# A change to a kernel

A Trainium2 kernel in Tile. Each change is traced through the code before it is run; then its result is given, and at the end why.

## The inputs

From the reference program:

~~~python
D_MODEL = 1024
BATCH = 1
SEQ = 512
DEPTH = 2
GRID_W = 64
CTX_LEN = 256
ATTN_HEAD_DIM = 64
ATTN_HEADS = 8
ATTN_KV_HEADS = 2
ATTN_Q_PER_KV = ATTN_HEADS // ATTN_KV_HEADS
ATTN_WIDTH = ATTN_HEADS * ATTN_HEAD_DIM
ATTN_KV_WIDTH = ATTN_KV_HEADS * ATTN_HEAD_DIM
Q_BLOCK = 128
ROPE_THETA = 10000.0
ROPE_AXIS_DIM = ATTN_HEAD_DIM // 2
GLA_HEADS = 4
GLA_DK = 64
GLA_DV = 128
GLA_K_WIDTH = GLA_HEADS * GLA_DK
GLA_V_WIDTH = GLA_HEADS * GLA_DV
GLA_GATE_RANK = 16
GLA_GATE_TEMP = 16.0
GLA_CHUNK = 64
SGU_GROUPS = 4
SGU_CHUNK = 128
SGU_WIDTH = 512
SGU_GROUP_DIM = SGU_WIDTH // SGU_GROUPS
DEEPNORM_ALPHA = (2 * DEPTH) ** 0.25
DEEPNORM_BETA = (8 * DEPTH) ** -0.25
EPS = 1e-6
SPLIT_SIZES = (
    ATTN_WIDTH, ATTN_KV_WIDTH, ATTN_KV_WIDTH, ATTN_WIDTH,
    GLA_K_WIDTH, GLA_K_WIDTH, GLA_V_WIDTH, GLA_GATE_RANK, GLA_GATE_RANK,
    GLA_V_WIDTH,
    SGU_WIDTH, SGU_WIDTH, SGU_WIDTH,
    D_MODEL, D_MODEL, D_MODEL,
)
PROJ_WIDTH = sum(SPLIT_SIZES)
def setup_inputs(seed: int = 0) -> dict:
    key = jax.random.key(seed)
    ks = iter(jax.random.split(key, 32))
    def nrm(shape, s):
        return jax.random.normal(next(ks), shape, jnp.float32) * s
    L, D = DEPTH, D_MODEL
    return {
        "x": nrm((BATCH, SEQ, D), 1.0),
        "c": nrm((BATCH, D), 1.0),
        "ctx": nrm((BATCH, CTX_LEN, D), 1.0),
        "c_ctx": nrm((D,), 1.0),
        "w_ada": nrm((L, D, 3 * D), 0.5 * D ** -0.5),
        "b_ada": nrm((L, 3 * D), 0.02),
        "w_in": nrm((L, D, PROJ_WIDTH), D ** -0.5),
        "attn_q_norm": 1.0 + nrm((L, ATTN_HEAD_DIM), 0.02),
        "attn_k_norm": 1.0 + nrm((L, ATTN_HEAD_DIM), 0.02),
        "gla_a2_f": nrm((L, GLA_GATE_RANK, GLA_K_WIDTH), GLA_GATE_RANK ** -0.5),
        "gla_ab_f": nrm((L, GLA_K_WIDTH), 0.1),
        "gla_a2_b": nrm((L, GLA_GATE_RANK, GLA_K_WIDTH), GLA_GATE_RANK ** -0.5),
        "gla_ab_b": nrm((L, GLA_K_WIDTH), 0.1),
        "gla_o_norm": 1.0 + nrm((L, GLA_DV), 0.02),
        "sgu_ln_g": 1.0 + nrm((L, SGU_WIDTH), 0.02),
        "sgu_ln_b": nrm((L, SGU_WIDTH), 0.02),
        "sgu_w": nrm((L, SGU_GROUPS, SGU_CHUNK, SGU_CHUNK), SGU_CHUNK ** -0.5),
        "sgu_b": 1.0 + nrm((L, SGU_GROUPS, SGU_CHUNK), 0.02),
        "w_br_attn": nrm((L, ATTN_WIDTH, D), ATTN_WIDTH ** -0.5 * DEEPNORM_BETA),
        "w_br_gla": nrm((L, GLA_V_WIDTH, D), GLA_V_WIDTH ** -0.5 * DEEPNORM_BETA),
        "w_br_sgu": nrm((L, SGU_WIDTH, D), SGU_WIDTH ** -0.5 * DEEPNORM_BETA),
        "w_out": nrm((L, D, D), D ** -0.5 * DEEPNORM_BETA),
        "post_ln_g": 1.0 + nrm((L, D), 0.02),
        "post_ln_b": nrm((L, D), 0.02),
    }
def setup_inputs(seed=0):
    import zlib
    import numpy as np
    out = dict(_drawn_inputs(seed))
    spreads = {}
    factors = {'ctx': 8.0,
     'c_ctx': 8.0,
     'b_ada': 8.0,
     'attn_q_norm': 8.0,
     'attn_k_norm': 8.0,
     'gla_a2_f': 8.0,
     'gla_ab_f': 8.0,
     'gla_a2_b': 8.0,
     'gla_ab_b': 8.0,
     'gla_o_norm': 64.0,
     'sgu_ln_g': 130.654,
     'sgu_ln_b': 119.783,
     'sgu_b': 125.952,
     'w_br_attn': 8.0}
    for name, (base, spread) in spreads.items():
        noise = np.random.default_rng([zlib.crc32(name.encode()), seed]).standard_normal(out[name].shape)
        drawn = base * np.exp(spread * noise) if base else spread * noise
        out[name] = __import__('jax').numpy.asarray(drawn.astype(out[name].dtype))
    for name, factor in factors.items():
        out[name] = (out[name] * factor).astype(out[name].dtype)
    return out
~~~

## The kernel

This version passes the check below. Parts that the changes do not touch are left out, as marked.

~~~python
from contextlib import ExitStack
import numpy as np
import concourse.bass as bass
import concourse.tile as tile
from concourse import mybir
from concourse._compat import with_exitstack
from concourse.masks import make_identity
F32 = mybir.dt.float32
F32R = mybir.dt.float32r
I32 = mybir.dt.int32
AF = mybir.ActivationFunctionType
ALU = mybir.AluOpType
AX = mybir.AxisListType
PSUM = bass.MemoryType.PSUM
NL, NCX, D = 512, 256, 1024
NT = NL + NCX
ALPHA = 4.0 ** 0.25
EPS = 1e-6
C_AQ, C_AK, C_AG = 0, 512, 768
C_GQ, C_GK, C_GV, C_GG = 1280, 1536, 1792, 2336
C_SU, C_SV, C_SG = 2848, 3360, 3872
C_MA, C_MG, C_MS = 4384, 5408, 6432
class Sched:
    LAT = {"PEACT": 197, "PEDVE": 196, "PEPOOL": 224, "ACTPE": 280, "ACTDVE": 140, "ACTPOOL": 172, "DVEPE": 215,
           "DVEACT": 130, "DVEPOOL": 160, "POOLPE": 160, "POOLACT": 120, "POOLDVE": 66}
    TABLE = {"Exp": "e", "Ln": "l", "Silu": "u", "Sigmoid": "g"}
    def __init__(self, nc):
        self.nc = nc
        self.ops = []
        self.tiles = {}
        self.tags = {}
        self.state = {}
        self.masks = {}
        self.bias = 0.0
        self.floor = -1e9
        self.label = "start"
        for n, e in (("PE", nc.tensor), ("ACT", nc.scalar), ("DVE", nc.vector), ("POOL", nc.gpsimd), ("SP", nc.sync)):
            setattr(self, n, _Eng(self, n, e))
    def tile(self, pool, shape, dt, tag, bufs, name, space):
        t = pool.tile(shape, dt, tag=tag, bufs=bufs, name=name)
        row = 1
        for d in shape[1:]:
            row *= d
        key = (space, tag)
        lst = self.tags.setdefault(key, (bufs, []))[1]
        self.tiles[t.tensor.name] = (row, key, len(lst), space)
        lst.append(t.tensor.name)
        return t
    def region(self, ap):
        name = ap.tensor.name
        if name not in self.tiles:
            return None
        row, _, _, space = self.tiles[name]
        p0, f0 = divmod(ap.offset, row)
        dims = ap.ap
        q = 0
        for i in range(p0 // 32, (p0 + dims[0][1] - 1) // 32 + 1):
            q |= 1 << i
        m = self.masks.get(dims[1:])
        if m is None:
            m = 1
            for st, n in reversed(dims[1:]):
                if st:
# ... lines 64 to 67 left out
        m <<= f0
        if space == "PS":
            q, m = 1, 1
        return name, q, m
    def record(self, eng, fn, outs, ins, cost, table=None, dens=0.0):
# ... lines 73 to 76 left out
        for name, q, m in rd:
            names.add(name)
            W, R = self.state.setdefault(name, ([], []))
            psum = self.tiles[name][3] == "PS"
            deps.update(j for j, q2, m2 in (W + R if psum else W) if q & q2 and m & m2)
        for name, q, m in wr:
            names.add(name)
            W, R = self.state.setdefault(name, ([], []))
            deps.update(j for j, q2, m2 in W + R if q & q2 and m & m2)
            W[:] = [x for x in W if x[1] & ~q or x[2] & ~m]
            R[:] = [x for x in R if x[1] & ~q or x[2] & ~m]
            W.append((i, q, m))
        for name, q, m in rd:
            self.state[name][1].append((i, q, m))
# ... lines 91 to 93 left out
    def alt(self, *ways):
        fns, costs = {}, {}
        for p, meth, k in ways:
            real = getattr(p.e, meth)
            outs = [k["out"]]
            ins = [v for q, v in k.items() if isinstance(v, bass.AP) and q != "out"]
            fns[p.n] = lambda real=real, k=k: real(**k)
            costs[p.n] = _cost(p.n, meth, outs, ins, k)
        return self.record(tuple(fns), fns, outs, ins, costs)
    def order(self):
# ... lines 104 to 139 left out
        def missing(i):
            for t in ops[i][3]:
                if t not in have:
                    yield t
        def can(i):
            need = {}
            for t in missing(i):
                k, idx = place[t]
                need.setdefault(k, []).append(idx)
            for k, l in need.items():
                if sorted(l) != list(range(alloc[k], alloc[k] + len(l))) or live[k] + len(l) > self.tags[k][0]:
                    return k
            return None
        def push(i):
            k = can(i)
            if k is not None:
                parked.setdefault(k, []).append(i)
                return
            for e in ops[i][0] if isinstance(ops[i][0], tuple) else (ops[i][0],):
                heapq.heappush(later[e], (at[i], i))
        def unpark(k):
            for i in parked.pop(k, []):
                push(i)
# ... lines 163 to 166 left out
        while done < n:
            best = None
            for e in engs:
                L, R = later[e], ready[e]
# ... lines 171 to 185 left out
            R, L = ready[e], later[e]
# ... lines 187 to 294 left out
    SWITCH = 400.0
    AHEAD = 5000.0
    TICK, COLS, WARM = 10240 / 3, 3060.0, 5500.0
    def issue(self):
        for i in self.order():
            fn = self.ops[i][1]
            (fn[self.gone[i]] if isinstance(fn, dict) else fn)()
            yield i
class _Eng:
    def __init__(self, sched, name, eng):
        self.s, self.n, self.e = sched, name, eng
    def __getattr__(self, meth):
        real = getattr(self.e, meth)
        s, n = self.s, self.n
        def call(*a, **k):
            aps = [x for x in a if isinstance(x, bass.AP)]
            outs, ins = [], []
            if "out" in k:
                outs.append(k["out"])
            else:
                outs.append(aps.pop(0))
            if isinstance(k.get("accum_out"), bass.AP):
                outs.append(k["accum_out"])
            ins = aps + [v for q, v in k.items() if isinstance(v, bass.AP) and q not in ("out", "accum_out")]
            return s.record(n, lambda: real(*a, **k), outs, ins, _cost(n, meth, outs, ins, k), _table(n, k), _dens(n, ins, k))
        return call
def _dens(n, ins, k):
    if n != "PE":
        return 0.0
    d = ins[0].ap[0][1] / 128.0
    return 0.7 * d if "tile_position" in k else d
def _table(n, k):
    f = str(k.get("func", "")).split(".")[-1]
    return Sched.TABLE.get(f) if n == "ACT" else None
def _cost(n, meth, outs, ins, k):
    o = outs[0]
    sz = 1
    for _, c in o.ap[1:]:
        sz *= c
    if n == "PE":
        if meth == "transpose":
            return 56.0 if ins[0].dtype == F32R else 109.0
        m = 1
        for _, c in ins[0].ap[1:]:
            m *= c
        if ins[0].dtype == F32R:
            return max(sz / 2.4 + 2.5, 0.84 * m)
        if "tile_position" in k:
            return 17.0 + 0.4 * sz
        return max(4 * sz / 2.4, 1.68 * m) + 4
    ptr = sum(isinstance(k.get(q), bass.AP) for q in ("scale", "bias", "scalar", "scalar1", "scalar2"))
    if n == "ACT":
        return 0.8333 * sz + (50 if str(ins[0].space).endswith(bass.MemoryType.PSUM) else 93) + 94.0 * ptr + (93.0 if len(outs) > 1 else 0)
    if n == "DVE":
        psum = any(str(x.space).endswith(bass.MemoryType.PSUM) for x in ins + outs)
        if meth == "reciprocal":
            return 8 * sz / 0.96 + 60
        if meth == "tensor_reduce" or meth == "bn_stats":
            sz = 1
            for _, c in ins[0].ap[1:]:
                sz *= c
        if meth in ("tensor_copy", "tensor_scalar", "memset") and not psum:
            return (sz / 2 + 64) / 0.96 + 62.0 * ptr
        return (sz + 64) / 0.96 + 62.0 * ptr
    if n == "POOL":
        if k.get("op") == ALU.pow:
            return 165.0 * sz + 300
        if meth == "tensor_tensor":
            return 2.08 * sz + 115
        if meth == "scalar_tensor_tensor":
            return 1.4 * sz + 95
        if meth == "memset":
            return 0.5 * sz + 50
        return 3.4 * sz + 150
    b = 4
    for _, c in o.ap:
        b *= c
    return b / 335.0
@with_exitstack
def kernel_body(ctx: ExitStack, tc: tile.TileContext, A, out, dbg=None):
    nc = tc.nc
    sc = Sched(nc)
    ACT, DVE, POOL, PE, SP = sc.ACT, sc.DVE, sc.POOL, sc.PE, sc.SP
    const = ctx.enter_context(tc.tile_pool(name="const", bufs=1))
    sb = ctx.enter_context(tc.tile_pool(name="sb", bufs=1))
    psp = ctx.enter_context(tc.tile_pool(name="psp", bufs=1, space=PSUM))
    dram = ctx.enter_context(tc.tile_pool(name="dram", bufs=1, space=bass.MemoryType.DRAM))
    BUFS = {"hl": 2, "hc": 2, "raw": 3, "hi": 5, "lo": 5, "S3": 8, "F3": 3, "Q2": 4, "sm": 6, "sg": 4, "sf": 4, "pas": 2}
    def T(tag, shape, dt=F32, name=None):
        return sc.tile(sb, shape, dt, tag, BUFS.get(tag, 1), name or tag, "SB")
    def PS(tag, shape, dt=F32):
        return sc.tile(psp, shape, dt, tag, 2, tag, "PS")
    def lab(x):
        sc.label = x
    def C(shape, dt=F32, name=None):
        return sc.tile(const, shape, dt, "c_" + name, 1, name, "SB")
    def dump(key, ap):
        if dbg is not None and key in dbg:
            SP.dma_start(out=dbg[key], in_=ap)
    def act(out, in_, func=AF.Copy, **kw):
        return ACT.activation(out=out, in_=in_, func=func, **kw)
    def tt(eng, out, in0, in1, op):
        return eng.tensor_tensor(out=out, in0=in0, in1=in1, op=op)
    def ts(eng, out, in0, s1, op0, s2=None, op1=None):
        if op1 is None:
            return eng.tensor_scalar(out=out, in0=in0, scalar1=s1, scalar2=None, op0=op0)
        return eng.tensor_scalar(out=out, in0=in0, scalar1=s1, scalar2=s2, op0=op0, op1=op1)
    def stt(eng, out, in0, s, in1, op0, op1):
        return eng.scalar_tensor_tensor(out=out, in0=in0, scalar=s, in1=in1, op0=op0, op1=op1)
    def f(ap):
        return ap.bitcast(F32)
    ident = C([128, 128], F32, name="ident")
    POOL.memset(ident, 0.0)
    POOL.affine_select(out=ident, in_=ident, pattern=[[-1, 128]], compare_op=ALU.not_equal, fill=1.0, base=0, channel_multiplier=1)
    identr = C([128, 128], F32R, name="identr")
    DVE.tensor_copy(identr, ident)
    mhalf = C([128, 16], F32, name="mhalf")
    POOL.memset(mhalf, -0.5)
    one = C([128, 1], F32, name="one")
    POOL.memset(one, 1.0)
    pk = C([128, 68], F32, name="pk")
    SP.dma_start(out=pk, in_=A["pk"])
    ccr, sel = pk[:, 0:16].rearrange("p (j k) -> p j k", j=2), pk[:, 16:20]
    bcols = [pk[:, 20:44], pk[:, 44:68]]
    masks = C([128, 6, 32], F32, name="masks")
    scv = C([128, 8, 32], F32, name="scv")
    def rsqrt_(dst, src, n, scale, eps=EPS):
        ts(POOL, dst, src, scale, ALU.mult, eps, ALU.add)
        tt(POOL, dst, dst, mhalf[:, 0:n], ALU.pow)
    def tta(out, in0, in1, op):
        k = dict(out=out, in0=in0, in1=in1, op=op)
        return sc.alt((DVE, "tensor_tensor", k), (POOL, "tensor_tensor", k))
    def split(hi, lo, src):
        act(hi, src)
        tta(lo, src, f(hi), ALU.subtract)
    def evac(out, in_):
        sc.bias -= EV
        sc.alt((ACT, "activation", dict(out=out, in_=in_, func=AF.Copy)), (DVE, "tensor_copy", dict(out=out, in_=in_)))
        sc.bias += EV
    def D_(name, shape):
        t = dram.tile(shape, F32, name=name)
        n = 1
        for d in shape:
            n *= d
        sc.tiles[t.tensor.name] = (n, ("DR", name), 0, "DR")
        sc.tags[("DR", name)] = (1, [t.tensor.name])
        return t
    CUT = 672
    FILL, GPROJ, EV = 8000.0, 4000.0, 20000.0
    WB = 20000.0
    def wgroup(src, nkb, c0, n):
        tiles = []
        for q in range(nkb // 2):
            if True:
                sc.bias -= WB
                raw = T("raw", [128, 2, n])
                SP.dma_start(
                    out=raw, in_=src[q * 256:(q + 1) * 256, c0:c0 + n].rearrange("(k p) n -> p k n", p=128)
                )
                hi = T("hi", [128, 2, n], F32R)
                lo = T("lo", [128, 2, n], F32R)
                split(hi, lo, raw)
                sc.bias += WB
            tiles += [(hi[:, 0], lo[:, 0]), (hi[:, 1], lo[:, 1])]
        return tiles
    def mm3(ps, L, R, first, last):
        PE.matmul(ps, L[0], R[0], start=first, stop=False)
        PE.matmul(ps, L[0], R[1], start=False, stop=False)
        PE.matmul(ps, L[1], R[0], start=False, stop=last)
    def cm(wt, o, m, X, seg, tag="p"):
        n = SEG[seg][0]
        ps = PS(tag, [128, n])[0:m]
        nk = len(wt)
        for k in range(nk):
            W = (wt[k][0][:, o:o + m], wt[k][1][:, o:o + m])
            mm3(ps, W, (X[seg][0](k), X[seg][1](k)) if callable(X[seg][0]) else (X[seg][0][:, k, :], X[seg][1][:, k, :]), k == 0, k == nk - 1)
        return ps
    def tm(wt, o, n, X, t, tag="p"):
        seg, off = ("c", t * 128) if t < 2 else ("l", (t - 2) * 128)
        ps = PS(tag, [128, n])
        nk = len(wt)
        for k in range(nk):
            W = (wt[k][0][:, o:o + n], wt[k][1][:, o:o + n])
            mm3(ps, (X[seg][0][:, k, off:off + 128], X[seg][1][:, k, off:off + 128]), W, k == 0, k == nk - 1)
        return ps
    SEG = {"l": (NL, NCX), "c": (NCX, 0)}
    def sl(seg):
        return slice(SEG[seg][1], SEG[seg][1] + SEG[seg][0])
    def ada_step(l, ca, cb, R, tag=("S3",) * 4):
        if len(tag) == 4:
            w = []
            for j, c in enumerate((ca, cb)):
                for h in range(2):
                    t = T(tag[2 * j + h], [128, 4, 128], name="wada")
                    SP.dma_start(out=t, in_=A["w_ada"][l, 512 * h:512 * h + 512, c:c + 128].rearrange("(k p) n -> p k n", p=128))
                    w.append(t)
        else:
            t = T(tag, [128, 2, 8, 128], name="wada")
            for i, c in enumerate((ca, cb)):
                SP.dma_start(out=t[:, i], in_=A["w_ada"][l, :, c:c + 128].rearrange("(k p) n -> p k n", p=128))
            w = [t[:, j // 2, 4 * (j % 2):4 * (j % 2) + 4] for j in range(4)]
        ps = PS("pt", [128, 128])
        for kk in range(4):
            for j in range(4):
                PE.matmul(ps[32 * j:32 * j + 32, :], scv[:, kk + 4 * (j % 2), :], w[j][:, kk, :],
                          start=(kk == 0), stop=(kk == 3), tile_position=(0, 32 * j))
        act(R, ps)
    def ada_col(l, kb, svec, bcol, tag=("S3",) * 4):
        R = T("Q2", [128, 128], name="R")
        ada_step(l, kb * 128, 1024 + kb * 128, R, tag)
        ps = PS("pt", [128, 4])
        PE.matmul(ps, R, sel, start=True, stop=True)
        ts(DVE, svec[:, kb, 0:2], ps[:, 0:2], bcol[:, kb:kb + 1], ALU.add)
        ts(DVE, svec[:, kb, 2:4], ps[:, 2:4], bcol[:, 8 + kb:9 + kb], ALU.add, 1.0, ALU.add)
    def ada_gate_rows(l, i, Rg):
        ada_step(l, 2048 + 256 * i, 2048 + 256 * i + 128, Rg[:, i])
    def ada_gate(Rg, gate, gb, selg):
        for i in range(4):
            ps = PS("pt", [128, 2, 2, 128])
            for st in range(2):
                for ab in range(2):
                    PE.matmul(ps[:, st, ab, :], selg[:, 2 * ab + st, :], Rg[:, i], start=True, stop=True)
            tt(DVE, gate[:, :, 256 * i:256 * i + 256], ps.rearrange("p s a n -> p s (a n)"),
               gb[:, 256 * i:256 * i + 256].unsqueeze(1).to_broadcast([128, 2, 256]), ALU.add)
    DVE.memset(scv, 0.0)
    act(scv[:, :, 0:2], ccr.rearrange("p j k -> p k j"), AF.Silu)
    x1d = D_("x1d", [NL, D])
    svecs = [C([128, 8, 4], F32, name=f"svec{l}") for l in range(2)]
    def new_h(l):
        X = {}
        for seg, tag in (("l", "hl"), ("c", "hc")):
            X[seg] = (T(tag, [128, 8, SEG[seg][0]], F32R, name=f"h{seg}h"), T(tag, [128, 8, SEG[seg][0]], F32R, name=f"h{seg}l"))
        return X
    def layer(l, X, start=None):
        full = l == 0
        segs = ["l", "c"] if full else ["l"]
        lat_t = [2, 3, 4, 5]
        all_t = [2, 3, 4, 5, 0, 1]
        q_t = all_t if full else lat_t
        NQ = NT if full else NL
        q0 = 0 if full else NCX
        def qs_(seg):
            s = sl(seg)
            return slice(s.start - q0, s.stop - q0)
        def qtile(t):
            return slice(t * 128 - q0, t * 128 - q0 + 128)
# ... lines 541 to 543 left out
        SP.dma_start(out=pkl, in_=A["pkl"][l])
# ... lines 545 to 547 left out
        pgc = pkl[:, 133:149].rearrange("p (w k) -> p w k", w=2)
        rope = [T("S3", [128, 2, 4, 64], name=f"rope{i}") for i in range(3)]
        SP.dma_start(out=rope[0], in_=A["rope"])
        for w in range(2):
            for cs in range(2):
                tta(rope[1 + w][:, cs], rope[0][:, cs], nrm[:, w].unsqueeze(1).to_broadcast([128, 4, 64]), ALU.mult)
        a2r = T("Q2", [128, 2, 256], name="a2r")
        SP.dma_start(out=a2r, in_=A["a2"][l])
        a2s = T("a2s", [128, 2, 256], F32R, name="a2s")
# ... lines 557 to 563 left out
        V = T("V", [128, 6, 2, 2, 64], F32R, name="V")
        kraw = T("S3", [128, 6, 2, 64], name="kraw")
        def ev_kv(ps, t):
            act(kraw[:, t], ps[:, 0:128].rearrange("p (h d) -> p h d", h=2))
            pv = ps[:, 128:256].rearrange("p (h d) -> p h d", h=2)
            act(V[:, t, :, 0, :], pv)
            tt(DVE, V[:, t, :, 1, :], pv, f(V[:, t, :, 0, :]), ALU.subtract)
# ... lines 571 to 653 left out
        for w, c0 in ((0, C_GK), (1, C_GQ)):
# ... lines 655 to 666 left out
        sc.bias += FILL
        def keep_cm(c0, name):
            d = D_(f"{name}{l}", [4, 128, NQ])
            for hf in range(2):
                wt = wgroup(w_in, 8, c0 + 256 * hf, 256)
                for b in range(2):
                    g = T("F3", [128, NQ], name="keep")
                    for seg in segs:
                        evac(g[:, qs_(seg)], cm(wt, 128 * b, 128, X, seg))
                    SP.dma_start(out=d[2 * hf + b], in_=g)
            return d
# ... lines 678 to 693 left out
        def queries(t, g):
            s = T("Q2", [128, 4, 2, 64], F32R, name="qs")
            act(s[:, :, 0], q[:, t, 4 * g:4 * g + 4])
            tta(s[:, :, 1], q[:, t, 4 * g:4 * g + 4], f(s[:, :, 0]), ALU.subtract)
            ps = PS("pt", [128, 4, 128], F32R)
            for h in range(4):
                PE.transpose(ps[:, h], s[:, h].rearrange("p a d -> p (a d)"), identr)
            qt = T("Q2", [128, 4, 128], F32R, name="qT")
            act(qt, f(ps))
            qTs[t, g] = qt
        def scores(t, g, pr):
# ... lines 705 to 708 left out
            if t < 2:
                S = [PS("s", [128, 2, 256])]
                P = [T("S3", [128, 2, 256], name="P")]
                heads = [(S[0][:, hh], P[0][:, hh]) for hh in range(2)]
            else:
                S = [PS("s", [128, 1, nk]) for _ in range(2)]
                P = [T("S3", [128, 1, nk], name="P") for _ in range(2)]
# ... lines 716 to 794 left out
        oT = T("T4", [128, 4, NQ], name="oT")
# ... lines 796 to 798 left out
        for pr in range(2):
# ... lines 800 to 804 left out
            E = [T("S3", [128, NT], name="Ek") for _ in range(2)]
# ... lines 806 to 814 left out
            U = {}
# ... lines 816 to 835 left out
            E = [T("S3", [128, NT], name="Eq") for _ in range(2)]
# ... lines 837 to 845 left out
            for gi in range(2):
# ... lines 847 to 850 left out
                for lv in range(8):
                    if lv == 0:
                        K = qk[:, pr, 0, gsl]
                        Q = qk[:, pr, 1, gsl]
                    else:
                        B, H = 1 << lv, 1 << (lv - 1)
                        nb = 128 // B
                        M = T("S3", [128, 2, ng * 128], name="M")
# ... lines 859 to 867 left out
                        K, Q = M[:, 0], M[:, 1]
# ... lines 869 to 918 left out
        dump(f"oT{l}", oT.rearrange("p a b -> p (a b)"))
        def ysplit(y, th, tl):
            yh = T(th, [128, 4, NQ], F32R, name="yh")
            yl = T(tl, [128, 4, NQ], F32R, name="yl")
            for b in range(4):
                for seg in segs:
                    split(yh[:, b, qs_(seg)], yl[:, b, qs_(seg)], y[:, b, qs_(seg)])
            return {s: (yh[:, :, qs_(s)], yl[:, :, qs_(s)]) for s in segs}
        def gate_mul(c0, y):
            for hf in range(2):
                wt = wgroup(w_in, 8, c0 + 256 * hf, 256)
                for b in range(2):
                    for seg in segs:
                        ps = cm(wt, 128 * b, 128, X, seg)
                        sg = T("F3", [128, NQ], name="sg")[:, 0:SEG[seg][0]]
                        act(sg, ps, AF.Silu)
                        ys = y[:, 2 * hf + b, qs_(seg)]
                        tta(ys, ys, sg, ALU.mult)
        def gate_kept(d, y):
            for b in range(4):
                g = T("S3", [128, NQ], name="kept")
                SP.dma_start(out=g, in_=d[b])
                act(g, g, AF.Silu)
                tta(y[:, b], y[:, b], g, ALU.mult)
# ... lines 943 to 958 left out
        SP.dma_start(out=lg, in_=A["sgu_ln_g"][l].partition_broadcast(128))
        SP.dma_start(out=lb, in_=A["sgu_ln_b"][l].partition_broadcast(128))
        SP.dma_start(out=bs, in_=A["sgu_b"][l].partition_broadcast(128))
        SP.dma_start(out=wsT, in_=A["sgu_wT"][l])
        ymix = T("T1", [128, 4, NQ], name="ymix")
        for t in q_t:
# ... lines 965 to 972 left out
            for g in range(4):
                PE.matmul(ps[:, g], sv[:, t, 128 * g:128 * g + 128], wsT[:, 128 * g:128 * g + 128], start=True, stop=True)
            tt(DVE, ymix[:, :, qtile(t)], ps, bs.rearrange("p (g t) -> p g t", g=4), ALU.add)
        for b in range(4):
            g = T("S3", [128, NQ], name="kept")
            SP.dma_start(out=g, in_=sud[b])
            tta(ymix[:, b], ymix[:, b], g, ALU.mult)
        gate_mul(C_SG, ymix)
        dump(f"ys{l}", ymix.rearrange("p a b -> p (a b)"))
        lab(f"{l}brA")
        mac = [T("T3", [128, 4, NQ], name="mac0"), T("T5", [128, 4, NQ], name="mac1")]
        def branch(i, Y, w_br, c_m, extra):
            for c4 in range(4):
                extra(c4)
                wm = wgroup(w_in, 8, c_m + 256 * c4, 256)
                sgs = []
                for b in range(2):
                    sg = T("F3", [128, NQ], name="sig")
                    for seg in segs:
                        act(sg[:, qs_(seg)], cm(wm, 128 * b, 128, X, seg), AF.Sigmoid)
                    sgs.append(sg)
                wb = wgroup(w_br, 4, 256 * c4, 256)
                for b in range(2):
                    blk = 2 * c4 + b
                    m = mac[blk // 4][:, blk % 4]
                    for seg in segs:
                        ps = cm(wb, 128 * b, 128, Y, seg)
                        s = qs_(seg)
                        if i == 0:
                            tt(DVE, m[:, s], ps, sgs[b][:, s], ALU.mult)
                        else:
                            tt(DVE, sgs[b][:, s], ps, sgs[b][:, s], ALU.mult)
                            tta(m[:, s], m[:, s], sgs[b][:, s], ALU.add)
        def extra_a(c4):
            if full:
                for kb in (2 * c4, 2 * c4 + 1):
                    ada_col(1, kb, svecs[1], bcols[1])
        branch(0, Ya, A["w_br_attn"][l], C_MA, extra_a)
        lab(f"{l}brG")
        Rg = T("Rg", [128, 4, 128], name="Rg")
        branch(1, ysplit(oT, "T0", "T2"), A["w_br_gla"][l], C_MG, lambda c4: ada_gate_rows(l, c4, Rg))
        lab(f"{l}ms")
        sgS = [T("T0", [128, 4, NQ], name="sgS0"), T("T2", [128, 4, NQ], name="sgS1")]
        for c4 in range(4):
            wm = wgroup(w_in, 8, C_MS + 256 * c4, 256)
            for b in range(2):
                blk = 2 * c4 + b
                for seg in segs:
                    act(sgS[blk // 4][:, blk % 4, qs_(seg)], cm(wm, 128 * b, 128, X, seg), AF.Sigmoid)
        Yh = T("T4", [128, 4, NQ], F32R, name="ysh")
        Yl = [T("S3", [128, NQ], F32R, name="ysl") for _ in range(4)]
        for b in range(4):
            for seg in segs:
                split(Yh[:, b, qs_(seg)], Yl[b][:, qs_(seg)], ymix[:, b, qs_(seg)])
        Ys = {s_: (lambda k, s_=s_: Yh[:, k, qs_(s_)], lambda k, s_=s_: Yl[k][:, qs_(s_)]) for s_ in segs}
        lab(f"{l}brS")
        Mx = {}
        for seg, tag in (("l", "hl"), ("c", "hc")):
            if seg in segs:
                n = SEG[seg][0]
                Mx[seg] = (T(tag, [128, 8, n], F32R, name=f"m{seg}h"), T(tag, [128, 8, n], F32R, name=f"m{seg}l"))
        for c4 in range(4):
            wb = wgroup(A["w_br_sgu"][l], 4, 256 * c4, 256)
            for b in range(2):
                blk = 2 * c4 + b
                for seg in segs:
                    ps = cm(wb, 128 * b, 128, Ys, seg)
                    s = qs_(seg)
                    sg = sgS[blk // 4][:, blk % 4, s]
                    m = mac[blk // 4][:, blk % 4, s]
                    tt(DVE, sg, ps, sg, ALU.mult)
                    tta(m, m, sg, ALU.add)
                    split(Mx[seg][0][:, blk], Mx[seg][1][:, blk], m)
        lab(f"{l}ada")
        gb = T("T1", [128, 3, 1024], name="gb")
        gate, gbias = gb[:, 0:2], gb[:, 2]
        SP.dma_start(out=gbias, in_=A["b_ada"][l, 2048:3072].partition_broadcast(128))
        selg = T("Q2", [128, 4, 128], name="selg")
        SP.dma_start(out=selg, in_=A["selg"])
        ada_gate(Rg, gate, gbias, selg)
        if not full:
            pg = T("T0", [128, 2, 1024], name="pg")
            SP.dma_start(out=pg[:, 0], in_=A["post_g"][l].partition_broadcast(128))
            SP.dma_start(out=pg[:, 1], in_=A["post_b"][l].partition_broadcast(128))
        if l:
            pgx = T("hc", [128, 2, 1024], name="pgx")
            SP.dma_start(out=pgx[:, 0], in_=A["post_g"][0].partition_broadcast(128))
            SP.dma_start(out=pgx[:, 1], in_=A["post_b"][0].partition_broadcast(128))
        rA = T("T3", [128, 3, 1024], name="rA")
        rB = T("T5", [128, 3, 1024], name="rB")
        r = {t: (rA if i < 3 else rB)[:, i % 3] for i, t in enumerate(q_t)}
        for t in q_t:
            src = A["ctx"][t * 128:t * 128 + 128] if t < 2 else (A["x"] if l == 0 else x1d)[(t - 2) * 128:(t - 1) * 128]
            SP.dma_start(out=r[t], in_=src)
            if l:
                tta(r[t], r[t], pgx[:, 0], ALU.mult)
                tta(r[t], r[t], pgx[:, 1], ALU.add)
        if full:
            GB = T("GB", [128, 2, 2, 8])
            sv1 = svecs[1].rearrange("p k (w s) -> p w s k", w=2)
            for st in range(2):
                tt(DVE, GB[:, st, 0], pgc[:, 0], sv1[:, 1, st], ALU.mult)
                tt(DVE, GB[:, st, 1], pgc[:, 1], sv1[:, 1, st], ALU.mult)
                tt(DVE, GB[:, st, 1], GB[:, st, 1], sv1[:, 0, st], ALU.add)
            Xn = new_h(1)
        stats = {t: T(f"st{t}", [128, 4, 6], name="st") for t in q_t}
        def finish(t):
            st = T("sf", [128, 16])
            DVE.bn_aggr(out=st[:, 12:14], in_=stats[t])
            rsqrt_(st[:, 13:14], st[:, 13:14], 1, 1.0)
            if full:
                ts(DVE, r[t], r[t], st[:, 12:13], ALU.subtract, st[:, 13:14], ALU.mult)
            if full:
                seg, off = ("c", t * 128) if t < 2 else ("l", (t - 2) * 128)
                si = 1 if t < 2 else 0
                for hf in range(2):
                    ps = PS("pt", [128, 4, 128])
                    for b in range(4):
                        k = 4 * hf + b
                        PE.transpose(ps[:, b], r[t][:, 128 * k:128 * k + 128], ident)
                    h = T("Q2", [128, 4, 128], name="hx")
                    for b in range(4):
                        g_, b_ = (GB[:, si, w, 4 * hf + b:4 * hf + b + 1] for w in range(2))
                        sc.alt((ACT, "activation", dict(out=h[:, b], in_=ps[:, b], func=AF.Identity, scale=g_, bias=b_)),
                               (DVE, "tensor_scalar", dict(out=h[:, b], in0=ps[:, b], scalar1=g_, scalar2=b_, op0=ALU.mult, op1=ALU.add)))
                    split(Xn[seg][0][:, 4 * hf:4 * hf + 4, off:off + 128], Xn[seg][1][:, 4 * hf:4 * hf + 4, off:off + 128], h)
                if t >= 2:
                    SP.dma_start(out=x1d[(t - 2) * 128:(t - 1) * 128], in_=r[t])
            else:
                nb = st[:, 14:15]
                stt(DVE, nb, st[:, 12:13], -1.0, st[:, 13:14], ALU.mult, ALU.mult)
                hs = slice(CUT, 1024)
                act(r[t][:, hs], r[t][:, hs], AF.Identity, scale=st[:, 13:14], bias=nb)
                tt(POOL, r[t][:, hs], r[t][:, hs], pg[:, 0, hs], ALU.mult)
                tt(POOL, r[t][:, hs], r[t][:, hs], pg[:, 1, hs], ALU.add)
                SP.dma_start(out=out[(t - 2) * 128:(t - 1) * 128, hs], in_=r[t][:, hs])
                hs = slice(0, CUT)
                stt(DVE, r[t][:, hs], r[t][:, hs], st[:, 12:13], pg[:, 0, hs], ALU.subtract, ALU.mult)
                stt(DVE, r[t][:, hs], r[t][:, hs], st[:, 13:14], pg[:, 1, hs], ALU.mult, ALU.add)
                SP.dma_start(out=out[(t - 2) * 128:(t - 1) * 128, hs], in_=r[t][:, hs])
        lab(f"{l}out")
        for c4 in range(4):
            wo = wgroup(A["w_out"][l], 8, 256 * c4, 256)
            cs_ = slice(256 * c4, 256 * c4 + 256)
            for t in q_t:
                ps = tm(wo, 0, 256, Mx, t)
                tmp = T("F3", [128, 256], name="otmp")
                tt(DVE, tmp, ps, gate[:, 1 if t < 2 else 0, cs_], ALU.mult)
                stt(DVE, r[t][:, cs_], r[t][:, cs_], ALPHA, tmp, ALU.mult, ALU.add)
                DVE.bn_stats(out=stats[t][:, c4], in_=r[t][:, cs_])
                if c4 == 3:
                    finish(t)
        return Xn if full else None
    X0 = new_h(0)
    def start0():
        sA, sB = PS("s", [128, 1024]), PS("s", [128, 1024])
        acc = {2: (sA[:, 0:512], sA[:, 512:768]), 3: (sB[:, 0:512], sB[:, 512:768]),
               4: (PS("p", [128, 512]), None), 5: (PS("p", [128, 512]), None)}
        Wh = [T(t_, [128, 4, 768], F32R, name="wh") for t_ in ("T0", "T1")]
        Wl = [T(t_, [128, 4, 768], F32R, name="wl") for t_ in ("T2", "T3")]
        W = [(Wh[k // 4][:, k % 4], Wl[k // 4][:, k % 4]) for k in range(8)]
        def mmt(t, k, o, ps):
            seg, off = ("c", t * 128) if t < 2 else ("l", (t - 2) * 128)
            H = (X0[seg][0][:, k, off:off + 128], X0[seg][1][:, k, off:off + 128])
            n = ps.shape[-1]
            mm3(ps, H, (W[k][0][:, o:o + n], W[k][1][:, o:o + n]), k == 0, k == 7)
        def mod(kb):
            ada_col(0, kb, svecs[0], bcols[0], ("T4", "T5", ("hi", "hi", "lo", "lo"), ("hi", "hi", "lo", "lo"))[kb % 4])
        mod(0)
        mod(1)
        for kb in range(8):
            if kb < 6:
                mod(kb + 2)
            xs = T("F3", [128, NT], name="xs")
            SP.dma_start(out=xs[:, sl("l")], in_=A["xT"][:, kb])
            SP.dma_start(out=xs[:, sl("c")], in_=A["ctxT"][:, kb])
            raw = T("S3", [128, 768], name="raw0")
            SP.dma_start(out=raw, in_=A["w_in"][0, kb * 128:kb * 128 + 128, 0:768])
            split(W[kb][0], W[kb][1], raw)
            for si, seg in enumerate(("l", "c")):
                v = xs[:, sl(seg)]
                ts(DVE, v, v, svecs[0][:, kb, 2 + si:3 + si], ALU.mult, svecs[0][:, kb, si:si + 1], ALU.add)
                split(X0[seg][0][:, kb], X0[seg][1][:, kb], v)
            for t in (2, 3, 4, 5):
                mmt(t, kb, 0, acc[t][0])
                if acc[t][1] is not None:
                    mmt(t, kb, 512, acc[t][1])
        sc.floor = len(sc.ops)
        def st_b(q, ev_kv):
            for t in (2, 3, 4, 5):
                act(q[:, t], acc[t][0].rearrange("p (h d) -> p h d", h=8))
                if acc[t][1] is not None:
                    ev_kv(acc[t][1], t)
            for t, o, n in ((4, 512, 256), (5, 512, 256), (0, 512, 256), (1, 512, 256), (0, 0, 512), (1, 0, 512)):
                ps = PS("p", [128, n])
                for k in range(8):
                    mmt(t, k, o, ps)
# ... lines 1170 to 1189 left out
def _layout(inp):
    a = {k: np.ascontiguousarray(np.asarray(v)) for k, v in inp.items()}
    c = np.ascontiguousarray
    d = {
        "xT": c(a["x"][0].T.reshape(8, 128, NL).transpose(1, 0, 2)),
        "ctxT": c(a["ctx"][0].T.reshape(8, 128, NCX).transpose(1, 0, 2)),
        "x": a["x"][0], "ctx": a["ctx"][0],
        "w_ada": a["w_ada"], "b_ada": a["b_ada"],
        "w_in": a["w_in"],
        "sgu_ln_g": a["sgu_ln_g"], "sgu_ln_b": a["sgu_ln_b"],
        "sgu_wT": c(a["sgu_w"].transpose(0, 3, 1, 2).reshape(2, 128, 512)),
        "sgu_b": a["sgu_b"].reshape(2, 512),
        "w_br_attn": a["w_br_attn"], "w_br_gla": a["w_br_gla"], "w_br_sgu": a["w_br_sgu"], "w_out": a["w_out"],
        "post_g": a["post_ln_g"], "post_b": a["post_ln_b"],
    }
    f4 = np.float32
    rep = lambda v: np.broadcast_to(v[:, None, :], (2, 128, v.shape[1]))
    cols = lambda v: v.reshape(2, -1, 128).transpose(0, 2, 1)
    d["pkl"] = c(np.concatenate([rep(a["attn_q_norm"]), rep(a["attn_k_norm"]), cols(a["gla_ab_f"]), cols(a["gla_ab_b"]),
                                 cols(a["gla_o_norm"]), cols(a["post_ln_g"]), cols(a["post_ln_b"])], axis=2))
    a2 = np.zeros((2, 4, 2, 16, 2, 256), f4)
    a2[:, :, 0, :, 0], a2[:, :, 1, :, 1] = a["gla_a2_f"][:, None], a["gla_a2_b"][:, None]
    d["a2"] = a2.reshape(2, 128, 2, 256)
    n = np.arange(NL)
    fr = f4(10000.0) ** (-np.arange(0, 32, 2, dtype=f4) / f4(32))
    ar = (n // 64).astype(f4)[:, None] * fr
    ac = (n % 64).astype(f4)[:, None] * fr
    ang = np.concatenate([ar, ar, ac, ac], axis=1).astype(f4)
    rope = np.stack([np.cos(ang), np.sin(ang)]).astype(f4)
    d["rope"] = c(rope.reshape(2, 4, 128, 64).transpose(2, 0, 1, 3))
    s, t = np.arange(128)[:, None] % 32, np.arange(32)[None, :]
    m = [2 * (s == t)] + [((s ^ t) >> (lv - 1)) == 1 for lv in range(1, 6)]
    d["masks"] = c(np.stack(m, axis=1).astype(f4))
    p = np.arange(128)
    rows = [(0, 32), (1, 33), (64, 96), (65, 97)]
    sel = np.stack([np.isin(p, r) for r in rows], axis=1).astype(f4)
    d["selg"] = c(np.repeat(sel[:, :, None], 128, axis=2))
    ba = cols(a["b_ada"])
    d["pk"] = c(np.concatenate([a["c"][0].reshape(8, 128).T, a["c_ctx"].reshape(8, 128).T, sel, ba[0], ba[1]], axis=1))
    return d
def kernel(**inputs):
    import concourse.bacc as _bacc
    import concourse.tile as _tile
    from concourse import mybir as _mybir
    from concourse.bass_utils import run_bass_kernel_spmd as _run
    nc = _bacc.Bacc("TRN2", target_bir_lowering=False, num_devices=1)
    arrays, aps = {}, {}
    for name, a in _layout(inputs).items():
        arrays[f"in_{name}_dram"] = a
        aps[name] = nc.dram_tensor(f"in_{name}_dram", a.shape, _mybir.dt.from_np(a.dtype), kind="ExternalInput").ap()
    out = nc.dram_tensor("out_0_dram", (NL, D), _mybir.dt.float32, kind="ExternalOutput").ap()
    with _tile.TileContext(nc) as tc:
        kernel_body(tc, aps, out)
    r = _run(nc, [arrays], core_ids=[0])
    return r.results[0]["out_0_dram"].reshape(1, NL, D)
~~~

## The check

Each version is built for the chip and then run in the instruction-level simulator with its race detector on. The run must end, and the outputs must be finite and agree with the reference within bounds. A version can fail by a data race, a semaphore race, a deadlock, NaN or inf, wrong values, a read of memory that it has not written, or a refusal by the build. The simulator fills memory that was never written with NaN and refuses most reads of bytes that still belong to an earlier tile. Tile gives a tile its slot at its first write; tiles of one tag take their slots in the order in which the code first writes them, while other ready work may be reordered; a deadlock over slots is found when the kernel is built.

## Change 1, to the kernel above

~~~diff
--- before.py
+++ after.py
@@ -51,6 +51,10 @@
         if name not in self.tiles:
             return None
         row, _, _, space = self.tiles[name]
+        if space == "DR":
+            a = ap.offset // 128
+            b = (ap.offset + sum(st * (n - 1) for st, n in ap.ap)) // 128
+            return name, 1, ((1 << (b - a + 1)) - 1) << a
         p0, f0 = divmod(ap.offset, row)
         dims = ap.ap
         q = 0
@@ -340,7 +344,7 @@
         if ins[0].dtype == F32R:
             return max(sz / 2.4 + 2.5, 0.84 * m)
         if "tile_position" in k:
-            return 17.0 + 0.4 * sz
+            return 24.5 + 0.4 * sz
         return max(4 * sz / 2.4, 1.68 * m) + 4
     ptr = sum(isinstance(k.get(q), bass.AP) for q in ("scale", "bias", "scalar", "scalar1", "scalar2"))
     if n == "ACT":
@@ -412,10 +416,13 @@
     POOL.memset(mhalf, -0.5)
     one = C([128, 1], F32, name="one")
     POOL.memset(one, 1.0)
-    pk = C([128, 68], F32, name="pk")
+    pk = C([128, 70], F32, name="pk")
     SP.dma_start(out=pk, in_=A["pk"])
     ccr, sel = pk[:, 0:16].rearrange("p (j k) -> p j k", j=2), pk[:, 16:20]
+    sel2 = pk[:, 68:70]
     bcols = [pk[:, 20:44], pk[:, 44:68]]
+    for b_ in bcols:
+        ts(DVE, b_[:, 8:16], b_[:, 8:16], 1.0, ALU.add)
     masks = C([128, 6, 32], F32, name="masks")
     scv = C([128, 8, 32], F32, name="scv")
     def rsqrt_(dst, src, n, scale, eps=EPS):
@@ -480,46 +487,64 @@
     SEG = {"l": (NL, NCX), "c": (NCX, 0)}
     def sl(seg):
         return slice(SEG[seg][1], SEG[seg][1] + SEG[seg][0])
-    def ada_step(l, ca, cb, R, tag=("S3",) * 4):
+    def ada_col(kb, tag):
         if len(tag) == 4:
             w = []
-            for j, c in enumerate((ca, cb)):
-                for h in range(2):
-                    t = T(tag[2 * j + h], [128, 4, 128], name="wada")
-                    SP.dma_start(out=t, in_=A["w_ada"][l, 512 * h:512 * h + 512, c:c + 128].rearrange("(k p) n -> p k n", p=128))
-                    w.append(t)
+            for j in range(4):
+                t = T(tag[j], [128, 4, 128], name="wada")
+                c, h = 1024 * (j // 2) + kb * 128, j % 2
+                SP.dma_start(out=t, in_=A["w_ada"][0, 512 * h:512 * h + 512, c:c + 128].rearrange("(k p) n -> p k n", p=128))
+                w.append(t)
         else:
             t = T(tag, [128, 2, 8, 128], name="wada")
-            for i, c in enumerate((ca, cb)):
-                SP.dma_start(out=t[:, i], in_=A["w_ada"][l, :, c:c + 128].rearrange("(k p) n -> p k n", p=128))
+            for i in range(2):
+                c = 1024 * i + kb * 128
+                SP.dma_start(out=t[:, i], in_=A["w_ada"][0, :, c:c + 128].rearrange("(k p) n -> p k n", p=128))
             w = [t[:, j // 2, 4 * (j % 2):4 * (j % 2) + 4] for j in range(4)]
         ps = PS("pt", [128, 128])
         for kk in range(4):
             for j in range(4):
                 PE.matmul(ps[32 * j:32 * j + 32, :], scv[:, kk + 4 * (j % 2), :], w[j][:, kk, :],
                           start=(kk == 0), stop=(kk == 3), tile_position=(0, 32 * j))
+        R = T("Q2", [128, 128], name="R")
         act(R, ps)
-    def ada_col(l, kb, svec, bcol, tag=("S3",) * 4):
-        R = T("Q2", [128, 128], name="R")
-        ada_step(l, kb * 128, 1024 + kb * 128, R, tag)
-        ps = PS("pt", [128, 4])
-        PE.matmul(ps, R, sel, start=True, stop=True)
-        ts(DVE, svec[:, kb, 0:2], ps[:, 0:2], bcol[:, kb:kb + 1], ALU.add)
-        ts(DVE, svec[:, kb, 2:4], ps[:, 2:4], bcol[:, 8 + kb:9 + kb], ALU.add, 1.0, ALU.add)
-    def ada_gate_rows(l, i, Rg):
-        ada_step(l, 2048 + 256 * i, 2048 + 256 * i + 128, Rg[:, i])
-    def ada_gate(Rg, gate, gb, selg):
-        for i in range(4):
-            ps = PS("pt", [128, 2, 2, 128])
-            for st in range(2):
-                for ab in range(2):
-                    PE.matmul(ps[:, st, ab, :], selg[:, 2 * ab + st, :], Rg[:, i], start=True, stop=True)
-            tt(DVE, gate[:, :, 256 * i:256 * i + 256], ps.rearrange("p s a n -> p s (a n)"),
-               gb[:, 256 * i:256 * i + 256].unsqueeze(1).to_broadcast([128, 2, 256]), ALU.add)
+        ps = PS("pt", [128, 2, 2])
+        PE.matmul(ps.rearrange("p w s -> p (w s)"), R, sel, start=True, stop=True)
+        tt(DVE, svecs[0][:, :, kb], ps, bcols[0][:, kb:16:8].unsqueeze(2).to_broadcast([128, 2, 2]), ALU.add)
+    def ada_rows(l, c0, n):
+        w = []
+        for j in range(4):
+            t = T("S3", [128, 2, n], name="wada")
+            SP.dma_start(out=t, in_=A["w_ada"][l, 256 * j:256 * j + 256, c0:c0 + n].rearrange("(k p) n -> p k n", p=128))
+            w.append(t)
+        ps = PS("pt", [128, n])
+        for kk in range(2):
+            for j in range(4):
+                PE.matmul(ps[32 * j:32 * j + 32, :], scv[:, 2 * j + kk, :], w[j][:, kk, :],
+                          start=(kk == 0), stop=(kk == 1), tile_position=(0, 32 * j))
+        R = T("Q2", [128, n], name="R")
+        act(R, ps)
+        return R
+    def ada_cols(l, c0, n):
+        R = ada_rows(l, c0, n)
+        b0, nb = c0 // 128, n // 128
+        ps = PS("pt", [128, nb, 2])
+        for b in range(nb):
+            PE.matmul(ps[:, b], R[:, 128 * b:128 * b + 128], sel2, start=True, stop=True)
+        tt(DVE, svecs[l].rearrange("p w k s -> p (w k) s")[:, b0:b0 + nb], ps,
+           bcols[l][:, b0:b0 + nb].unsqueeze(2).to_broadcast([128, nb, 2]), ALU.add)
+    def ada_gate(l, c0, n, gd):
+        R = ada_rows(l, 2048 + c0, n)
+        b = T("Q2", [2, n], name="gbias")
+        SP.dma_start(out=b, in_=A["b_ada"][l, 2048 + c0:2048 + c0 + n].partition_broadcast(2))
+        ps = PS("pt", [2, n])
+        PE.matmul(ps, sel2, R, start=True, stop=True)
+        tt(DVE, b, ps, b, ALU.add)
+        SP.dma_start(out=gd[:, c0:c0 + n], in_=b)
     DVE.memset(scv, 0.0)
     act(scv[:, :, 0:2], ccr.rearrange("p j k -> p k j"), AF.Silu)
     x1d = D_("x1d", [NL, D])
-    svecs = [C([128, 8, 4], F32, name=f"svec{l}") for l in range(2)]
+    svecs = [C([128, 2, 8, 2], F32, name=f"svec{l}") for l in range(2)]
     def new_h(l):
         X = {}
         for seg, tag in (("l", "hl"), ("c", "hc")):
@@ -1005,12 +1030,15 @@
                             tta(m[:, s], m[:, s], sgs[b][:, s], ALU.add)
         def extra_a(c4):
             if full:
-                for kb in (2 * c4, 2 * c4 + 1):
-                    ada_col(1, kb, svecs[1], bcols[1])
+                for g in ((0, 1), (2, 3), (4,), (5,))[c4]:
+                    ada_cols(1, 384 * g, min(384, 2048 - 384 * g))
         branch(0, Ya, A["w_br_attn"][l], C_MA, extra_a)
         lab(f"{l}brG")
-        Rg = T("Rg", [128, 4, 128], name="Rg")
-        branch(1, ysplit(oT, "T0", "T2"), A["w_br_gla"][l], C_MG, lambda c4: ada_gate_rows(l, c4, Rg))
+        gd = D_(f"gate{l}", [2, 1024])
+        def extra_g(c4):
+            if c4 < 3:
+                ada_gate(l, 384 * c4, min(384, 1024 - 384 * c4), gd)
+        branch(1, ysplit(oT, "T0", "T2"), A["w_br_gla"][l], C_MG, extra_g)
         lab(f"{l}ms")
         sgS = [T("T0", [128, 4, NQ], name="sgS0"), T("T2", [128, 4, NQ], name="sgS1")]
         for c4 in range(4):
@@ -1044,12 +1072,9 @@
                     tta(m, m, sg, ALU.add)
                     split(Mx[seg][0][:, blk], Mx[seg][1][:, blk], m)
         lab(f"{l}ada")
-        gb = T("T1", [128, 3, 1024], name="gb")
-        gate, gbias = gb[:, 0:2], gb[:, 2]
-        SP.dma_start(out=gbias, in_=A["b_ada"][l, 2048:3072].partition_broadcast(128))
-        selg = T("Q2", [128, 4, 128], name="selg")
-        SP.dma_start(out=selg, in_=A["selg"])
-        ada_gate(Rg, gate, gbias, selg)
+        gate = T("T1", [128, 2, 1024], name="gate")
+        for st in range(2 if full else 1):
+            SP.dma_start(out=gate[:, st], in_=gd[st].partition_broadcast(128))
         if not full:
             pg = T("T0", [128, 2, 1024], name="pg")
             SP.dma_start(out=pg[:, 0], in_=A["post_g"][l].partition_broadcast(128))
@@ -1069,7 +1094,7 @@
                 tta(r[t], r[t], pgx[:, 1], ALU.add)
         if full:
             GB = T("GB", [128, 2, 2, 8])
-            sv1 = svecs[1].rearrange("p k (w s) -> p w s k", w=2)
+            sv1 = svecs[1].rearrange("p w k s -> p w s k")
             for st in range(2):
                 tt(DVE, GB[:, st, 0], pgc[:, 0], sv1[:, 1, st], ALU.mult)
                 tt(DVE, GB[:, st, 1], pgc[:, 1], sv1[:, 1, st], ALU.mult)
@@ -1137,7 +1162,7 @@
             n = ps.shape[-1]
             mm3(ps, H, (W[k][0][:, o:o + n], W[k][1][:, o:o + n]), k == 0, k == 7)
         def mod(kb):
-            ada_col(0, kb, svecs[0], bcols[0], ("T4", "T5", ("hi", "hi", "lo", "lo"), ("hi", "hi", "lo", "lo"))[kb % 4])
+            ada_col(kb, ("T4", "T5", ("hi", "hi", "lo", "lo"), ("hi", "hi", "lo", "lo"))[kb % 4])
         mod(0)
         mod(1)
         for kb in range(8):
@@ -1151,7 +1176,7 @@
             split(W[kb][0], W[kb][1], raw)
             for si, seg in enumerate(("l", "c")):
                 v = xs[:, sl(seg)]
-                ts(DVE, v, v, svecs[0][:, kb, 2 + si:3 + si], ALU.mult, svecs[0][:, kb, si:si + 1], ALU.add)
+                ts(DVE, v, v, svecs[0][:, 1, kb, si:si + 1], ALU.mult, svecs[0][:, 0, kb, si:si + 1], ALU.add)
                 split(X0[seg][0][:, kb], X0[seg][1][:, kb], v)
             for t in (2, 3, 4, 5):
                 mmt(t, kb, 0, acc[t][0])
@@ -1223,9 +1248,9 @@
     p = np.arange(128)
     rows = [(0, 32), (1, 33), (64, 96), (65, 97)]
     sel = np.stack([np.isin(p, r) for r in rows], axis=1).astype(f4)
-    d["selg"] = c(np.repeat(sel[:, :, None], 128, axis=2))
+    sel2 = np.stack([p % 32 == 0, p % 32 == 1], axis=1).astype(f4)
     ba = cols(a["b_ada"])
-    d["pk"] = c(np.concatenate([a["c"][0].reshape(8, 128).T, a["c_ctx"].reshape(8, 128).T, sel, ba[0], ba[1]], axis=1))
+    d["pk"] = c(np.concatenate([a["c"][0].reshape(8, 128).T, a["c_ctx"].reshape(8, 128).T, sel, ba[0], ba[1], sel2], axis=1))
     return d
 def kernel(**inputs):
     import concourse.bacc as _bacc
~~~

### Trace

1. The diff, hunk by hunk.
 - `region`: DRAM tiles get a mask of 128-element blocks running from first to last address.
 - `_cost`: one constant, 17.0 to 24.5.
 - `pk`: 68 to 70 columns, with `sel2` at 68:70; columns 8:16 of both `bcols` gain 1.0 in place.
 - `ada_step`, the old `ada_col`, `ada_gate_rows` and the old `ada_gate` become `ada_col(kb, tag)`, `ada_rows`, `ada_cols` and `ada_gate`. Tags S3, Q2, pt, T4, T5, hi and lo are involved. `svecs` becomes [128, 2, 8, 2].
 - `extra_a` and `extra_g`: chunks of 384 columns. A DRAM tile `gate{l}` [2, 1024] is added, and tag Rg goes.
 - `gate` under T1 is filled by DMA broadcast; `selg` is gone.
 - `sv1`, `mod` and the `start0` scalars are reindexed; `_layout` drops `selg` and adds `sel2`.

2. DRAM mask. Writes are `gd[:, c0:c0 + n]`, with pattern [[1024, 2], [1, n]].
 - c0=0, n=384: a=0, last address 1024+383=1407, b=10.
 - c0=384: a=3, last 1791, b=13.
 - c0=768, n=256: a=6, last 2047, b=15.
 - Read `gd[0]` covers blocks 0..7 and `gd[1]` covers 8..15, a stride of zero adding nothing.

 Does each read meet all three writes? Row 0 meets 0..10, 3..13 and 6..15. Row 1 meets them at 8..10, 8..13 and 8..15. Does a later write drop an earlier one from `W`? The line `x[2] & ~m` keeps the first (blocks 0..2 lie outside the second) and the second (3..5 lie outside the third). For `x1d`, each 128-row slice is 1024 whole blocks, so slices stay apart. `sc.tiles` holds "DR" for these names, so the branch is reached. Lines of `record` and `region` are left out; the printed ones suffice for this mask.

3. The real order of gd write then read. Both are DMAs on SP, and the Trainium skill's DMA page says that two DMAs on one queue are not ordered, so a semaphore wait is needed. `gd` comes from `dram.tile`, so Tile records its accesses and places the wait on the producing DMAs. The writer precedes the reader in the recorded list and, by step 2, in the issued order. The RAW edge therefore exists on each of the three writes.

4. `pk` width. Layout: 8 + 8 + 4 + 24 + 24 + 2 = 70, which matches the tile. `ccr` is 0:16, `sel` 16:20, `bcols` 20:44 and 44:68, `sel2` 68:70. The in-place add covers block columns 8..15, the scale part of 24 blocks, and the old code added 1.0 to exactly those. Is 1.0 then added twice? The new adds use only `ALU.add` of ps and bcols, so it enters once. Does the gate see it? The gate bias is loaded from `A["b_ada"]`, not from `bcols`. `ts` is defined above this point, and `op1` is None, so a single-op `tensor_scalar` is issued. The adds follow the `pk` DMA on the same tile.

5. `ada_col`, kb=0. For j=0..3, c = 0, 0, 1024, 1024 and h = 0, 1, 0, 1: the same weights in the same order as before. The matmul reads `scv[:, kk + 4 * (j % 2), :]`, unchanged. `R` is now requested after `ps` and written at once by `act`, so Q2 order follows write order. `ps` [128, 2, 2] receives four columns: sel rows (0,32), (1,33), (64,96), (65,97), that is shift/c, shift/ctx, scale/c, scale/ctx, matching (w s). `bcols[0][:, kb:16:8]` gives kb and kb+8; for kb=7, 7 and 15, two elements, broadcast to [128, 2, 2]. The output `svecs[0][:, :, kb]` is [128, 2, 2]. `start0` reads `[:, 1, kb, si]` as multiplier and `[:, 0, kb, si]` as addend. These agree.

6. `ada_rows`, n=384. Tile [128, 2, 384] is 3072 bytes per partition, equal to `raw0` [128, 768] under S3, so the slot does not grow. Row 256j+128k+p pairs with `scv[:, 2 * j + kk, :]`, whose block number is 2j+kk. For j=3, kk=1: rows 896..1023, block 7. Each quadrant holds a quarter of the K sum. PSUM is 384×4 = 1536 bytes, within one bank. Does a `start` in quadrant 1 clear quadrant 0's bits? The skill's PSUM page states that on trn2 the cleared zone is the bank times the quadrants written, and each matmul writes exactly 32 partitions in its own quadrant. No group is disturbed. All 128 rows of `ps` are written, since `scv` has 32 columns with 2..31 zero, so `act(R, ps)` reads nothing unwritten.

7. `sel2` is p%32==0 for c and p%32==1 for ctx. Summing rows 0, 32, 64, 96 adds the four quarters, which is what step 6 needs.

8. `ada_cols`. g=0 gives c0=0, n=384, b0=0, nb=3; g=2 gives 768, b0=6, blocks 6, 7, 8 across the shift/scale boundary; g=5 gives 1920, n=128, b0=15, nb=1. The map ((0,1),(2,3),(4,),(5,)) covers blocks 0..15 once. Each `PE.matmul(ps[:, b], ...)` starts its own group in one bank; can a later start spoil an earlier result? A start clears bits and not data, and none accumulates. "(w k)" index w*8+k equals the column block, and the bias slice uses the same index. `sv1[:, 1, st]` is then scale over k, stride 2, shape [128, 8], matching `pgc`. All blocks are written in branch 0, before `GB` reads them.

9. `ada_gate`. c0 = 0, 384, 768 with n = 384, 384, 256; c4=3 does nothing; total 1024. `matmul(ps, sel2, R)`: K=128, M=2, N=n, output [2, n]. `tt` has one PSUM input and one SBUF input, both at partition 0. The output `b` is written first by DMA over all [2, n]. Row 0 is c and row 1 ctx, and the output multiply picks `1 if t < 2 else 0`, consistent.

10. `gate` under T1: 2×1024×4 = 8192 bytes, below the tag's 12288. With full false only `gate[:, 0]` is filled. Is `gate[:, 1]` read in layer 1? `q_t` is `lat_t` = 2..5, so index 0 only. In layer 0 both rows are loaded. The old T1 tile `ymix` is last read by the `Ys` split, coded earlier.

11. pt order per chunk is ps1, ps2, then the next ps1; with two buffers ps1 frees on `act(R, ps)`, and ps2 needs `R`. Q2 holds R and gbias of four. Two chunks in c4=0 ask for eight S3 tiles in turn, each freed by its matmuls. Could a cycle form? R's slot needs an earlier ps2 to finish, and that needs an earlier R, a pt slot and, in `ada_gate`, gbias, all coded earlier, so the chain runs backwards in code order and ends. Lines of `order` are left out.

12. Names. `A["selg"]` has no printed reader left, and `Rg` none. The callers of `keep_cm`, which also names DRAM tiles, are left out; nothing printed shows a clash with the DRAM name `gate0`.

13. Forecast. No fault was found in indices, bias, quadrant sums or coverage. The riskiest new access is the broadcast read `gd[st].partition_broadcast(128)` after three strided DMA writes. It is closed by `dram.tile` tracking together with the new range mask in `region`. The version is expected to run clean and agree with the reference.

Verdict before the run: it passes the check (chance of passing: 87 in 100).

### Result

The version passed the check.

## Why change 1 passed

A near version produced NaN or inf:

~~~text
NonfiniteError: gate0_1062 has 81920 nan elements, 62.5%
~~~

From that version to this one:

~~~diff
--- before.py
+++ after.py
@@ -52,4 +52,8 @@
             return None
         row, _, _, space = self.tiles[name]
+        if space == "DR":
+            a = ap.offset // 128
+            b = (ap.offset + sum(st * (n - 1) for st, n in ap.ap)) // 128
+            return name, 1, ((1 << (b - a + 1)) - 1) << a
         p0, f0 = divmod(ap.offset, row)
         dims = ap.ap
~~~

The easiest place to break is the read of row 1: `SP.dma_start(out=gate[:, st], in_=gd[st].partition_broadcast(128))` with st=1. `issue` replays the recorded operations in the order that `order` chooses, so Tile is sure to see a write before a read only if `record` found the edge from their regions.

Without the `space == "DR"` branch, `divmod(ap.offset, row)` uses row = 2048, the whole tile as `D_` registers it. The mask then comes from `dims[1:]`, shifted by the offset, and takes nothing from the leading dimension. A write `gd[:, c0:c0 + n]` leads with [1024, 2], so its second row drops out: the three writes mark elements 0 to 1023. The row 1 read starts at 1024 and marks 1024 to 2047. They share no bit, so there is no edge; row 0 does meet all three.

The message fits: 81920 / 0.625 = 131072 = 128 × 1024, one broadcast row, and 81920 / 128 = 640 = 1024 − 384. Likely the row 1 read was issued after the first chunk and before the other two; the message names only the tile.

The new mask runs from the first to the last address: blocks 0 to 10, 3 to 13 and 6 to 15 against 8 to 15. The deciding rule is in the code. In the earlier kernel gate rows stayed in SBUF (`Rg`), and `x1d` is written and read by equal row slices.

The trace in hindsight. The forecast was right. Step 2 decided it: it tested the row 1 read against all three writes, and the recount gives the same blocks, 8 to 10, 8 to 13 and 8 to 15, with every write kept in `W`. Step 3 then carried that edge into the issued order, and step 13 named this read as the riskiest access. It did not work out that the old mask missed row 1; the near run supplies that.



Step 11 leans on the left-out lines of `order`, and step 12 on the left-out `keep_cm` callers. The pass settles both doubts: no slot cycle and no harmful name clash. A run on a chip: not run.

To carry over. When a kernel with its own dependency recorder starts to pass data through a DRAM tile, compute the recorder's mask for each write and each read, above all where the write's leading dimension steps rows and the read takes a single row at an offset.
